# A change to a kernel

A Trainium2 kernel in raw Bass. Each change is traced through the code before it is run; then its result is given, and at the end why.

## The inputs

From the reference program:

~~~python
D_MODEL = 1024
BATCH = 1
SEQ = 1024
DEPTH = 1
N_MIXERS = 4
GROUP_W = D_MODEL // N_MIXERS
D_MIX = N_MIXERS * GROUP_W
NORM_EPS = 1e-6
POOL_WINDOWS = (2, 4, 8, 16)
POOL_CG = GROUP_W // 4
HEAD_DIM = 64
ATT_HEADS = GROUP_W // HEAD_DIM
ATT_KV_HEADS = 2
ATT_WINDOW = 128
ATT_BLOCK = 128
CONV_W = 3
RWKV_HEAD = 64
RWKV_HEADS = GROUP_W // RWKV_HEAD
LORA_W = 32
LORA_A = 32
LORA_V = 32
LORA_G = 64
RWKV_GN_EPS = 64e-5
N_A = GROUP_W
N_B = (ATT_HEADS + 2 * ATT_KV_HEADS) * HEAD_DIM
N_C = 3 * GROUP_W
N_D = 3 * GROUP_W + LORA_W + LORA_A + LORA_G
N_IN = N_A + N_B + N_C + N_D
N_GROUPS = 4
EXP_PER_GROUP = 8
N_EXPERTS = N_GROUPS * EXP_PER_GROUP
TOP_K_IN_GROUP = 2
D_EXPERT = 128
kernel_name = 'hybrid_parallel_heads_hmoe'
~~~

The reference program's inputs, by name, type and shape:

~~~text
x: float32 [1, 1024, 1024]
c: float32 [1, 1024]
w_ada: float32 [1, 1024, 6144]
b_ada: float32 [1, 6144]
norm1_g: float32 [1, 1024]
norm2_g: float32 [1, 1024]
w_in: float32 [1, 1024, 2432]
w_out: float32 [1, 1024, 1024]
pool_w: float32 [1, 4, 64, 64]
pool_scale: float32 [1, 256]
attn_sinks: float32 [1, 4]
conv_w: float32 [1, 3, 256]
rwkv_mu: float32 [1, 896]
rwkv_w0: float32 [1, 256]
rwkv_w2: float32 [1, 32, 256]
rwkv_a0: float32 [1, 256]
rwkv_a2: float32 [1, 32, 256]
rwkv_g2: float32 [1, 64, 256]
rwkv_k_k: float32 [1, 256]
rwkv_k_a: float32 [1, 256]
rwkv_r_k: float32 [1, 256]
rwkv_ln_g: float32 [1, 256]
rwkv_ln_b: float32 [1, 256]
rwkv_v0: float32 [0, 256]
rwkv_v1: float32 [0, 256, 32]
rwkv_v2: float32 [0, 32, 256]
moe_w_grp: float32 [1, 1024, 4]
moe_b_grp: float32 [1, 4]
moe_w_exp: float32 [1, 1024, 32]
moe_b_exp: float32 [1, 32]
moe_w_gate: float32 [1, 32, 1024, 128]
moe_w_up: float32 [1, 32, 1024, 128]
moe_w_down: float32 [1, 32, 128, 1024]
final_g: float32 [1024]
~~~

## The kernel

This version passes the check below. Parts that the changes do not touch are left out, as marked.

~~~python
# ... lines 1 to 4 stand in the diff
F32 = mybir.dt.float32
I32 = mybir.dt.int32
U32 = mybir.dt.uint32
ALU = mybir.AluOpType
ACT = mybir.ActivationFunctionType
AX = mybir.AxisListType
ds = bass.ds
P = 128
D = 1024
T = 1024
KD = D // P
NT = T // P
HD = 64
CH = 64
PAD = 16
TW = T + PAD
EPS = 1e-6
# ... lines 22 to 34 left out
ORDER = [B_Q, B_Q + 1, B_KEY, B_VAL, B_POOL, B_POOL + 1, *range(B_BG, NB), *range(B_R, B_POOL)]
# ... lines 36 to 38 left out
COL_POOL, COL_ATT, COL_CONV, COL_RWKV = 0, 256, 768, 1536
ZB = 7
R_ADA, R_G1, R_G2, R_MU, R_W0, R_A0, R_KK, R_KA, R_RK, R_LNG, R_LNB, R_PS, R_CW, NR = \
# ... lines 42 to 47 stand in the diff
    return (3, 5, 7, 8)[m]
class Chain:
    def __init__(self, eng, sem):
        self.eng, self.sem, self.base, self.n, self.loop = eng, sem, 0, 0, None
    def at(self):
        return self.base + self.n if self.loop is None else self.loop[0] * self.loop[1] + (self.base + self.n)
# ... lines 54 to 56 left out
    def wait(self):
        self.eng.wait_ge(self.sem, self.at())
    def step(self, ins):
        self.note(ins)
        self.wait()
    def enter(self, reg, per):
        self.base, self.n, self.loop = self.base + self.n, 0, (reg, per)
# ... lines 64 to 66 left out
        self.base, self.n, self.loop = self.base + per * turns, 0, None
def build(nc, w, out):
    ctx = ExitStack()
    with ctx:
        def sb(name, shape, dt=F32):
            return ctx.enter_context(nc.sbuf_tensor(name, shape, dt))
        def sem(name):
            return ctx.enter_context(nc.semaphore(name))
        PS = [ctx.enter_context(nc.psum_tensor(f"bank{i}", [P, 512], F32)) for i in range(8)]
        xn2_d = nc.dram_tensor("xn2_d", [T, D], F32, kind="Internal")
        y_d = nc.dram_tensor("y_d", [2 * T, D], F32, kind="Internal")
        REG_P = sb("REG_P", [P, NB * TW])
        REG_W = sb("REG_W", [P, 15360])
        REG_Y = sb("REG_Y", [P, 8192])
# ... lines 81 to 88 left out
        hT, o = area(REG_W, 0, KD, T)
        A_ATT = o
        xsq, o = area(REG_W, o, 2, D)
        xin, _ = area(REG_Y, 0, NT, D)
        A_WIN = 15360 - 2 * KD * P
        win, _ = area(REG_W, A_WIN, 2, KD, P)
        ada, _ = area(REG_P, 0, 4, KD, 512)
# ... lines 96 to 107 left out
        acc, o = area(REG_P, 4 * KD * 512, 4, 512)
# ... lines 109 to 154 left out
        x1, o = area(REG_P, 0, NT, D)
        xn2, o = area(REG_P, o, 2, D)
# ... lines 157 to 163 left out
        for reg, at in places:
# ... lines 165 to 174 left out
        fg, o = area(REG_Y, o, D)
# ... lines 176 to 198 left out
        yab = [area(REG_W, j * 2 * D, 2, D)[0] for j in range(NT - 1)] + [area(REG_P, NT * D, 2, D)[0]]
        ident = sb("ident", [P, P])
# ... lines 201 to 213 left out
        mhalf = sb("mhalf", [P, 8])
        prow = sb("prow", [NR, P])
        pc = sb("pc", [P, NR])
# ... lines 217 to 221 left out
        cc = sb("cc", [P, KD])
        ct = sb("ct", [P, KD])
        mod = sb("mod", [P, 48])
        s1 = sb("s1", [P, KD])
        s2 = sb("s2", [P, KD])
        hp = sb("hp", [P, 8])
        brk = sb("brk", [P, 2, P])
# ... lines 229 to 236 stand in the diff
        sm = sb("sm", [P, 4])
        rd = sb("rd", [P, 4])
        nrm = sb("nrm", [P, 8])
        nrp = sb("nrp", [P, 8])
        nrT = sb("nrT", [8, P])
        S = sb("S", [P, 5, 2, HD])
# ... lines 243 to 253 left out
        def mskb():
            return msk[:, :, :].rearrange("p a t -> p (a t)").unsqueeze(1).to_broadcast([P, 4, 2 * CH])
        def identb(n):
            return identq[:, :].unsqueeze(1).to_broadcast([P, n, CH])
        v = {n: w[n] for n in w}
        xd = v["x"].rearrange("b t d -> (b t) d")
# ... lines 260 to 266 stand in the diff
                 "w_go w_tanh w_lora w_th w_tha w_sg w_gg w_L w_exp w_sq w_ss w_nrm w_nrp w_nrt w_nrT w_nrb w_nbu "
                 "w_ops w_tok w_tka w_abp w_ab w_akp w_ak w_bl w_x1 w_xp w_xa w_xta w_t1p w_t1 w_x2p w_x2t w_w1p w_w1 w_uzp w_uz "
                 "w_rgp w_G w_re w_pre w_hp w_S w_yp w_y w_mean w_yc w_bonp w_bon w_yT "
                 "wo_ld xr_ld op_ps op_x1 op_xn op_tp op_ta op_td op_lg op_lgd "
# ... lines 271 to 273 left out
                 "rt_c rt_e1 rt_e2 rt_oh f_go ov_go f_x2 f_o").split()
        s = {n: sem(n) for n in names}
        s_ada = [sem(f"ld_ada{i}") for i in range(4)]
# ... lines 277 to 284 left out
        ada_v = v["w_ada"].rearrange("l (p k) n -> (l p) k n", k=KD)
# ... lines 286 to 291 left out
        def _(sp):
            def row(n, r, k):
                return sp.dma_start(prow[r:r + k, :], v[n])
            sp.dma_start(cc[:, :], v["c"].rearrange("b (p k) -> (b p) k", k=KD)).then_inc(s["ld_c"], 16)
            def load_ada(b):
                sp.dma_start(ada[:, b], ada_v[:, :, b * 512:(b + 1) * 512]).then_inc(s_ada[b], 16)
# ... lines 298 to 314 stand in the diff
                    for n in range(2):
                        c0 = COL_ATT + (b - B_Q + 2 * n) * HD
                        sp.dma_start(win[:, u, :, n * HD:(n + 1) * HD], win_v[:, :, c0:c0 + HD]).then_inc(s_win[u], 16)
# ... lines 318 to 331 left out
            sp.wait_ge(s["const_ready"], 1)
# ... lines 333 to 338 left out
            sp.dma_start(sink[:, :], v["attn_sinks"].to_broadcast([P, 4])).then_inc(s["ld_misc"], 16)
            sp.dma_start(rbias[:, 0:GROUPS], v["moe_b_grp"].to_broadcast([P, GROUPS])).then_inc(s["ld_misc"], 16)
            sp.dma_start(rbias[:, GROUPS:], v["moe_b_exp"].to_broadcast([P, E])).then_inc(s["ld_misc"], 16)
            sp.dma_start(wr[:, :, 0:GROUPS], v["moe_w_grp"].rearrange("l (k p) n -> (l p) k n", p=P)).then_inc(s["ld_misc"], 16)
            sp.dma_start(wr[:, :, GROUPS:], v["moe_w_exp"].rearrange("l (k p) n -> (l p) k n", p=P)).then_inc(s["ld_misc"], 16)
            for i in range(2):
                sp.dma_start(gtb[:, i], v["b_ada"][:, (2 + 3 * i) * D:(3 + 3 * i) * D].to_broadcast([P, D])).then_inc(s["ld_misc"], 16)
            sp.wait_ge(s["acc_ready"], 4)
            for i in range(2, NB):
                sp.wait_ge(s["proj_ps"], i - 1)
                load_win(i)
                for h in range(2 * (i - 4), 2 * (i - 4) + 2) if 4 <= i < 12 else ():
                    if h >= 2:
                        sp.wait_ge(s["acb_ready"], h - 1)
                    sp.dma_start(adb[:, h % 2], ada_v[:, :, 2048 + h * 256:2304 + h * 256]).then_inc(s_ada[h % 2], 16)
# ... lines 354 to 357 left out
            for j in range(NT):
                sp.dma_start(x1[:, j], xd[j * P:(j + 1) * P, :]).then_inc(s["xr_ld"], 16)
            def load_expert(u, e, done):
                for dst, src in ((wg, wg_v), (wu, wu_v), (wd, wd_v)):
                    if isinstance(e, int):
                        sp.dma_start(dst[u], src[:, e]).then_inc(done, 16)
                    else:
                        sp.dma_start(dst[u].unsqueeze(1), src[:, ds(e, 1)]).then_inc(done, 16)
            for e in range(5):
                load_expert(e, e, s_w[e])
            for j in range(NT):
                sp.wait_ge(s["op_xn"], j + 1)
                sp.dma_start(xn2_d[j * P:(j + 1) * P, :], xn2[:, j % 2]).then_inc(s_st[j % 2], 16)
# ... lines 371 to 373 left out
            sp.dma_start(fg, v["final_g"].rearrange("(o n) -> o n", o=1).to_broadcast([P, D])).then_inc(s["xr_ld"], 16)
# ... lines 375 to 388 left out
            for j in range(NT):
                for n in range(2):
                    sp.dma_start(yab[j][:, n], y_d[n * T + j * P:n * T + (j + 1) * P, :]).then_inc(s_w[j], 16)
            for j in range(NT):
                sp.wait_ge(s["f_o"], j + 1)
                sp.dma_start(outd[j * P:(j + 1) * P, :], yab[j][:, 0]).then_inc(s_fo, 16)
            sp.wait_ge(s_fo, 16 * NT)
        @block.gpsimd
        def _(gp):
            ch = Chain(gp, s["chain_pool"])
            def keep(o_, in_, pattern, base, cm, op=ALU.is_ge, fill=0.0):
                ch.step(gp.affine_select(out=o_, in_=in_, compare_op=op, fill=fill, base=base, pattern=pattern,
                                         channel_multiplier=cm))
            ch.note(gp.memset(ident[:, :], 0.0))
# ... lines 403 to 405 left out
            keep(ident[:, :], ident[:, :], [[-1, P]], 0, 1, ALU.not_equal, 1.0)
            ch.note(gp.memset(bones[0:64, 0:64], 1.0))
            ch.step(gp.memset(bones[64:P, 64:P], 1.0))
            gp.memset(mhalf[:, :], -0.5).then_inc(s["const_ready"], 1)
            gp.wait_ge(s["const_ready"], 1)
# ... lines 411 to 420 stand in the diff
            ch.step(gp.memset(lmf, 0.0))
            for l in range(6):
# ... lines 423 to 427 left out
            for c in range(2):
# ... lines 429 to 431 left out
                ch.step(gp.tensor_copy(identq[rr, :], ident[rr, rr]))
            ch.step(gp.iota(disti, pattern=[[1, 2 * P]], base=-P, channel_multiplier=-1))
# ... lines 434 to 450 left out
            gp.wait_ge(s["sh_ps"], 1)
# ... lines 452 to 458 left out
            for c in range(2):
                u = pT[:, B_POOL + c]
                src, dst, steps = u, pm1, 2 + 2 * c
                for n in range(steps):
# ... lines 463 to 470 left out
                    src, dst = dst, (pm2 if dst is pm1 else pm1)
# ... lines 472 to 487 left out
            def turn(m):
                for l in range(1, 6):
# ... lines 490 to 493 left out
                    gp.tensor_tensor(bl[:, l % 2], ab[:, :, 0, :], lmask[:, l:l + 1, :].to_broadcast([P, 8, CH]), ALU.mult)\
# ... lines 495 to 499 left out
            norm_power(front_norm(0))
            for m in range(TURNS):
# ... lines 502 to 508 stand in the diff
            gp.wait_ge(s_st[0], 16 * NT // 2)
            gp.wait_ge(s_st[1], 16 * NT // 2)
# ... lines 511 to 515 left out
            def pause():
                ch.note(gp.tensor_tensor(junk[:, :], mhalf[:, 0:1], mhalf[:, 0:1], ALU.mult))
# ... lines 518 to 563 left out
                gp.wait_ge(s["ov_sc"], i * 16 + 16)
                gather_overflow(i + (E + 1))
                gp.sem_inc(s["ov_go"], 1)
# ... lines 567 to 573 stand in the diff
                return pe.matmul(o_, l, r, start=start, stop=stop, skip_group_check=True)
            def columns(out_, sums, n):
                for q in range(n):
                    last = mm(out_[:, q:q + 1], sums[:, q * P:(q + 1) * P], ones[:, 0:1])
                return last
# ... lines 579 to 609 stand in the diff
            def shift_columns():
                for b in range(2):
                    pe.wait_ge(s["acc_ready"], b + 3)
                    last = columns(PS[7][:, 4 * b:4 * b + 4], acc[:, b], 4)
                last.then_inc(s["sh_ps"], 1)
            def shifted_out(i):
                pe.wait_ge(s["sh_ready"], 1)
                for k in range(KD):
                    last = mm(PS[6 - i][:, 0:1], win[:, i, k, :], mod[:, M_SH1 + k:M_SH1 + k + 1], k == 0, k == KD - 1)
                last.then_inc(s["proj_ps"], 1)
            def second_block():
                pe.wait_ge(s_win[1], 32)
                for k in range(KD):
# ... lines 623 to 626 left out
                    for h in range(2):
                        last = mm(PS[2 + h][:, :], win[:, 1, k, :], hT[:, k, h * 512:(h + 1) * 512], k == 0, k == KD - 1)
                    last.then_inc(s["proj_k"], 1)
                shifted_out(1)
            def project(par, loads, done, mid=None, shifted=False):
                pe.wait_ge(s_win[par], loads)
                if done is not None:
                    pe.wait_ge(s["proj_act"], done)
                    pe.wait_ge(s["proj_dve"], done)
                for k in range(KD):
# ... lines 637 to 643 stand in the diff
            def scores(nb):
                first = isinstance(nb, int) and nb == 0
                k0 = 1 if first else 0
                ks = slice(nb * P + (PAD - P * (1 - k0)), nb * P + PAD + P) if isinstance(nb, int) else \
# ... lines 648 to 652 left out
                for h in range(4):
                    last = mm(PS[4 + h // 2][:, (h % 2) * 256 + k0 * P:(h % 2) * 256 + 256], qz[:, h, :], pT[:, B_KEY, ks])
# ... lines 655 to 660 left out
            def flip_probs(nb, par, nxt=True):
                k0 = 1 if isinstance(nb, int) and nb == 0 else 0
# ... lines 663 to 670 left out
            def outputs(nb, par):
                k0 = 1 if isinstance(nb, int) and nb == 0 else 0
# ... lines 673 to 700 left out
            def beside(g, u, gates):
# ... lines 702 to 762 left out
            def norm_flip(k):
                pe.wait_ge(s["w_nrp"], k)
                pe.transpose(PS[4][0:8, P:2 * P], nrp[:, :], ident[:, :]).then_inc(s["w_nrt"], 1)
# ... lines 766 to 775 left out
            def mean_sums(m):
# ... lines 777 to 779 left out
                mm(PS[5][:, :], bones[:, :], yb.rearrange("p a t -> p (a t)")).then_inc(s["w_mean"], 1)
# ... lines 781 to 786 left out
            def pairs(left, m, done):
                for n in range(2):
                    for hh in range(2):
                        at = (n * 2 + hh) * P
                        for c, q in ((0, 0), (1, 1), (1, 0), (0, 1)):
# ... lines 792 to 794 left out
                            if n == 1 and hh == 1 and (c, q) in ((1, 0), (0, 1)):
                                last.then_inc(s[done], 1)
# ... lines 797 to 801 left out
            def turn(m):
# ... lines 803 to 867 left out
                for n in range(2):
                    for hh in range(2):
                        at = (n * 2 + hh) * HD
# ... lines 871 to 879 left out
                for n in range(2):
                    for hh in range(2):
                        at = (n * 2 + hh) * HD
# ... lines 883 to 892 left out
                for c in range(2):
                    wait("w_G", 2, c + 1)
                    wait("w_re", 2, c + 1)
                    for n in range(2):
                        for h in range(4):
                            i, at = n * 4 + h, (n * 2 + h // 2) * HD
# ... lines 899 to 905 left out
                for n in range(2):
                    for c in range(2):
# ... lines 908 to 910 left out
                        for h in range(4):
                            at = (n * 2 + h // 2) * HD
                            last = mm(PS[2 + c][hb(h), at:at + HD], G[hb(h), n, c, h // 2, :], S[hb(h), i % 5, h // 2, :], False, True)
                        last.then_inc(s["w_hp"], 1)
                        for h in range(4):
                            at = (n * 2 + h // 2) * HD
# ... lines 917 to 943 left out
            for j in range(NT):
                if j + 1 < NT:
                    out_main(j + 1)
                pe.wait_ge(s["op_xn"], j + 1)
# ... lines 948 to 964 left out
            mm(PS[7][:, 256:256 + NT * E], ones[:, :], flat).then_inc(s["rt_pos"], 1)
# ... lines 966 to 1011 left out
        def _(act):
            def fn(o_, i_, f=ACT.Copy, **kw):
                return act.activation(o_, i_, f, **kw)
            act.wait_ge(s["ld_c"], 16)
            fn(ct[:, :], cc[:, :], ACT.Tanh, scale=0.5).then_inc(s["silu_t"], 1)
# ... lines 1017 to 1040 stand in the diff
                    pT[:, ds(blk, 1), PAD:PAD + 512].rearrange("p o t -> p (o t)")
                if blk is None and i in MIXED:
                    b = ORDER[i]
                    fn(dst, PS[2 * par][:, :], scale=om[:, b:b + 1]).then_inc(s["proj_act"], 1)
                else:
                    fn(dst, PS[2 * par][:, :]).then_inc(s["proj_act"], 1)
            def queries(nb):
                first = isinstance(nb, int) and nb == 0
                k0 = 1 if first else 0
                tok = slice(nb * P + PAD, nb * P + PAD + P) if isinstance(nb, int) else ds(nb * P + PAD, P)
                at = slice(nb * P + PAD - P * (1 - k0), nb * P + PAD + P) if isinstance(nb, int) else ds(nb * P + (PAD - P), 2 * P)
# ... lines 1052 to 1057 left out
                fn(vs[:, k0 * P:], pT[:, B_VAL, at]).then_inc(s["att_q"], 1)
            def values(nb, par):
                k0 = 1 if isinstance(nb, int) and nb == 0 else 0
                act.wait_ge(s["att_vps"], nb + 1)
                fn(vt[:, par, k0:, :], PS[6][:, k0 * P:256].rearrange("p (a b) -> p a b", b=P)).then_inc(s["att_v"], 1)
            def exps(nb, par):
                k0 = 1 if isinstance(nb, int) and nb == 0 else 0
# ... lines 1065 to 1067 left out
                fn(es[:, :], es[:, :], ACT.Exp).then_inc(s["att_p"], 1)
            def flipped(nb):
                k0 = 1 if isinstance(nb, int) and nb == 0 else 0
# ... lines 1071 to 1074 left out
            for i in range(2):
                act.wait_ge(s["b0_ready"], i + 1)
                fn(pT[:, ORDER[i], PAD:PAD + 512], PS[2 * i][:, :], ACT.Identity, bias=b0[:, i:i + 1]).then_inc(s["proj_act"], 1)
# ... lines 1078 to 1099 left out
            for i in range(4):
                c, h = i // 2, i % 2
                act.wait_ge(s["pool_ps"], c + 1)
                fn(yT[:, c, h * 512:(h + 1) * 512], PS[6 + h][:, :], scale=pc[:, R_PS + c:R_PS + c + 1]).then_inc(s["pool_y"], 1)
# ... lines 1104 to 1107 left out
            def squash(m):
# ... lines 1109 to 1115 left out
                fn(lt[64:128, :], z6[64:128, :], ACT.Tanh, scale=0.5).then_inc(s["w_tanh"], 1)
                for p in range(2):
                    last = fn(sq[:, p], pT[:, B_K + p, PAD + m * W2:PAD + (m + 1) * W2], ACT.Square,
                              scale=pc[:, R_KK + p:R_KK + p + 1])
                last.then_inc(s["w_sq"], 1)
            def rates(m):
                for i, (dst, done) in enumerate(((lw, "w_th"), (aa, "w_tha"))):
                    act.wait_ge(s["w_lora"], 3 * m + i + 1)
                    for p in range(2):
                        last = fn(dst[:, p], PS[6 + i][:, p * W2:(p + 1) * W2], ACT.Tanh, scale=0.5,
                                  bias=hp[:, 2 * i + p:2 * i + p + 1])
                    last.then_inc(s[done], 1)
            def out_gate(m):
                act.wait_ge(s["w_lora"], 3 * m + 3)
                fn(gg[:, m % 3].rearrange("p a t -> p (a t)"), PS[7][:, :]).then_inc(s["w_gg"], 1)
            def decays(m):
# ... lines 1132 to 1134 left out
                fn(iP, Lc, ACT.Exp, scale=-1.0).then_inc(s["w_exp"], 1)
            def squares(m):
                act.wait_ge(s["w_yc"], m + 1)
                fn(sqt, yb, ACT.Square).then_inc(s["w_sq"], 1)
            def turn(m):
# ... lines 1140 to 1142 left out
                for i, (dst, bank) in enumerate(((bt, 2), (kt, 3), (vt_, 2))):
                    wait("w_tok", 4, i + 1)
                    fn(dst.rearrange("p n d -> p (n d)"), PS[bank][:, :]).then_inc(s["w_tka"], 1)
                wait("w_tok", 4, 4)
                fn(wk[:, :, 1, :], PS[3][:, :].rearrange("p (i d) -> p i d", d=HD)).then_inc(s["w_tka"], 1)
                for n in range(2):
                    wait("w_xp", 2, n + 1)
                    fn(xx[:, 4 * n:4 * n + 4, :], PS[2 + n][:, 0:256].rearrange("p (h t) -> p h t", h=4)).then_inc(s["w_xa"], 1)
# ... lines 1151 to 1153 left out
                fn(wk[:, :, 0, :], PS[6][:, :].rearrange("p (i d) -> p i d", d=HD)).then_inc(s["w_w1"], 1)
# ... lines 1155 to 1169 left out
                for n in range(2):
                    wait("w_uzp", 2, n + 1)
                    fn(uz[:, 4 * n:4 * n + 4].rearrange("p h a d -> p (h a d)"), PS[n][:, :], scale=-1.0).then_inc(s["w_uz"], 1)
                if more:
                    decays(m + 1)
                for i in range(4):
                    n, c = i // 2, i % 2
                    wait("w_hp", 4, i + 1)
                    for p in range(2):
                        at = (n * 2 + p) * HD
                        last = fn(S[:, (4 * m + i + 1) % 5, p, :], PS[2 + c][:, at:at + HD], scale=pend[:, m % 2, p, i:i + 1])
                    last.then_inc(s["w_S"], 1)
                    if n == 1:
                        wait("w_yp", 2, c + 1)
                        fn(yb.rearrange("p q (n c t) -> p n q c t", n=2, c=2)[:, :, :, c, :],
# ... lines 1185 to 1192 left out
            def modulated(dst, j, count, tr, done, bank=4):
                act.wait_ge(s[tr], count)
                for k in range(4):
                    last = fn(dst[:, k, :], PS[bank][:, k * P:(k + 1) * P], ACT.Identity, scale=s2[:, k:k + 1],
                              bias=mod[:, M_SH2 + k:M_SH2 + k + 1])
# ... lines 1198 to 1204 stand in the diff
            act.wait_ge(s["rt_e1"], 2)
            fn(small["e2"], small["e2"], ACT.Exp).then_inc(s["rt_e2"], 1)
            act.wait_ge(s["rt_n"], 1)
# ... lines 1208 to 1212 left out
            def hidden(e, par, pre="m_", free=True):
# ... lines 1214 to 1216 left out
                fn(th[:, par, :], PS[2 + par][:, 0:P], ACT.Tanh, scale=0.5).then_inc(s[pre + "th"], 1)
# ... lines 1218 to 1223 left out
            n_ov = act.value_load(idy[0:1, 0:1], min_val=1, max_val=OVT)
            with act.Fori(0, n_ov) as i:
                modulated(xt[:, 0], 0, i + (E + 1), "m_tx", "m_xa", 0)
# ... lines 1227 to 1235 stand in the diff
            tt, ts, stt = dve.tensor_tensor, dve.tensor_scalar, dve.scalar_tensor_tensor
            def flat3(ap):
                return ap.rearrange("p a t -> p (a t)")
            dve.wait_ge(s["ld_c"], 16)
# ... lines 1240 to 1277 stand in the diff
            ch.note(ts(hp[:, 0:4], pc[:, R_W0:R_W0 + 4], 0.5, None, ALU.mult))
            ch.note(ts(hp[:, 4:6], pc[:, R_KA:R_KA + 2], 0.5, None, ALU.mult))
            ch.note(ts(hp[:, 6:8], pc[:, R_KA:R_KA + 2], -0.5, 1.0, ALU.mult, ALU.add))
# ... lines 1281 to 1302 stand in the diff
            dve.wait_ge(s["sh_ps"], 1)
            tt(mod[:, 0:8], PS[7][:, 0:8], pc[:, 0:8], ALU.add).then_inc(s["sh_ready"], 1)
# ... lines 1305 to 1311 stand in the diff
            dve.wait_ge(s["sel_ready"], 1)
            dve.reciprocal(rc16[:, :, :], rc16[:, :, :]).then_inc(s["rt_c"], 1)
            def projected(i, par, blk=None):
                dve.wait_ge(s["proj_ps"], i + 1)
                dst = pT[:, ORDER[i], PAD + 512:PAD + 1024] if blk is None else \
                    pT[:, ds(blk, 1), PAD + 512:PAD + 1024].rearrange("p o t -> p (o t)")
                if blk is not None or i not in MIXED:
                    dve.tensor_copy(dst, PS[2 * par + 1][:, :]).then_inc(s["proj_dve"], 1)
                    return
                b = ORDER[i]
                mu = pc[:, R_MU + b:R_MU + b + 1]
                ch.step(ts(dst, PS[2 * par + 1][:, :], om[:, b:b + 1], None, ALU.mult))
# ... lines 1324 to 1326 left out
                stt(hi, PS[2 * par + 1][:, 0:511], mu, hi, ALU.mult, ALU.add).then_inc(s["proj_dve"], 1)
# ... lines 1328 to 1331 left out
            def softmax(nb, par):
                k0 = 1 if isinstance(nb, int) and nb == 0 else 0
# ... lines 1334 to 1342 left out
                ts(nm[:, :], mx[:, :], -1.0, None, ALU.mult).then_inc(s["att_nm"], 1)
# ... lines 1344 to 1349 left out
            def flipped(nb):
                k0 = 1 if isinstance(nb, int) and nb == 0 else 0
# ... lines 1352 to 1354 left out
            dve.wait_ge(s["ss_ready"], NT)
            dve.wait_ge(s["hT_tr"], NT)
# ... lines 1357 to 1360 left out
            for i in range(2):
                dve.wait_ge(s["b0_ready"], i + 1)
                ts(pT[:, ORDER[i], PAD + 512:PAD + 1024], PS[2 * i + 1][:, :], b0[:, i:i + 1], None, ALU.add).then_inc(s["proj_dve"], 1)
# ... lines 1364 to 1366 left out
            def half_blocks(n, loads):
                if not isinstance(n, int) or n >= 1:
                    dve.wait_ge(s["mod2_ps"], n)
                for par in range(2):
                    dve.wait_ge(s_ada[par], loads)
                    summed(acb[:, par], adb[:, par], "acb_ready")
            def gate_columns(n):
                dve.wait_ge(s["mod2_ps"], n + 1)
                dst = gtb[:, n // 6, (n % 2) * 512:(n % 2 + 1) * 512]
                tt(dst, dst, PS[6][:, :], ALU.add).then_inc(s["mod2_ready"], 1)
            def mod_columns(n):
                dve.wait_ge(s["mod2_ps"], n + 1)
                tt(mod[:, ds(n * 4 + 16, 4)], PS[6][:, 0:4], pc[:, ds(n * 4 + 16, 4)], ALU.add).then_inc(s["mod2_ready"], 1)
# ... lines 1380 to 1423 left out
            def sigmoid(m):
                dve.wait_ge(s["w_tanh"], m + 1)
                ts(lt[64:128, :], lt[64:128, :], 0.5, 0.5, ALU.mult, ALU.add).then_inc(s["w_sg"], 1)
            def norm_scale(k, a, b, op0, op1):
                dve.wait_ge(s["w_ss"], k)
                ts(nrm[:, :], PS[4][:, 0:8], a, b, op0, op1).then_inc(s["w_nrm"], 1)
# ... lines 1430 to 1463 left out
            def centred(m):
                dve.wait_ge(s["w_mean"], m + 1)
                stt(flat3(yb), PS[5][:, :], -1.0 / HD, flat3(yb), ALU.mult, ALU.add).then_inc(s["w_yc"], 1)
# ... lines 1467 to 1476 left out
            def turn(m):
# ... lines 1478 to 1516 left out
                for c in range(2):
                    wait("w_rgp", 2, c + 1)
                    tt(G[:, :, c].rearrange("p n q d -> p n q d"), PS[2 + c][:, 256:512].rearrange("p (n q d) -> p n q d", n=2, q=2),
                       identq[:, :].unsqueeze(1).unsqueeze(1).to_broadcast([P, 2, 2, CH]), ALU.add).then_inc(s["w_G"], 1)
# ... lines 1521 to 1545 left out
            def modulated(dst, count, tr, done, bank=5):
                dve.wait_ge(s[tr], count)
                for k in range(4, KD):
                    last = ts(dst[:, k, :], PS[bank][:, (k - 4) * P:(k - 3) * P], s2[:, k:k + 1],
                              mod[:, M_SH2 + k:M_SH2 + k + 1], ALU.mult, ALU.add)
                last.then_inc(s[done], 1)
            for j in range(NT):
                dve.wait_ge(s["op_ps"], j + 1)
                if j >= 2:
                    dve.wait_ge(s_st[j % 2], 16 * (j // 2))
                for h in range(2):
                    ch.note(tt(xn2[:, j % 2, h * 512:(h + 1) * 512], PS[2 * (j % 2) + h][:, :], gtb[:, 0, h * 512:(h + 1) * 512],
# ... lines 1558 to 1566 stand in the diff
            dve.wait_ge(s["op_lgd"], NT)
            q = small
            def b3(ap, n):
                return ap.unsqueeze(2).to_broadcast([P, NT, n])
            def row3(ap, n):
                return ap.unsqueeze(1).to_broadcast([P, NT, n])
            L = lg[:, :, 0:GROUPS]
            X = lg[:, :, GROUPS:]
            def pick(vals, n, top, where, hot):
# ... lines 1576 to 1578 left out
                ch.step(ts(key, key, -64.0, 64.0, ALU.mult, ALU.add))
# ... lines 1580 to 1598 left out
            ch.step(dve.tensor_reduce(q["gp"], rt["gb"], AX.X, ALU.add))
# ... lines 1600 to 1620 left out
            ts(idy[:, 0:1], rt["ci"][:, E - 1:E], 1.0, None, ALU.max).then_inc(s["rt_n"], 1)
            sides = [(rt["oh1"], q["i1"], q["g1"], q["q1"], q["b1"], q["c1"], rt["tmp"]),
                     (rt["oh2"], q["i2"], q["g2"], q["q2"], q["b2"], q["c2"], rt["ky"])]
            def step(f):
                for n, side in enumerate(sides):
                    ch.note(f(n, *side))
                ch.wait()
# ... lines 1628 to 1647 left out
            for c in range(4):
                r = slice(4 * c, 4 * c + 4)
                tt(lanes[:, r], i128.unsqueeze(1).to_broadcast([P, 4, CAP]),
                   tif[:, 1, r].unsqueeze(2).to_broadcast([P, 4, CAP]), ALU.is_equal).then_inc(s["rt_hot"], 1)
# ... lines 1652 to 1666 left out
            def hidden(e, par, pre="m_", free=True):
# ... lines 1668 to 1671 left out
                stt(ac[:, par, :], a1[:, par, :], 0.5, PS[2 + par][:, P:2 * P], ALU.mult, ALU.mult).then_inc(s[pre + "act"], 1)
# ... lines 1673 to 1696 left out
            def sums(j):
                dve.wait_ge(s_w[j], 48 * (E // RING) + 32)
                ch.step(tt(x1[:, j], x1[:, j], yab[j][:, 0], ALU.add))
                tt(x1[:, j], x1[:, j], yab[j][:, 1], ALU.add).then_inc(s["f_x2"], 1)
# ... lines 1701 to 1712 stand in the diff
def kernel(**inputs):
    import numpy as _np
    import concourse.bacc as _bacc
    from concourse import mybir as _mybir
    from concourse.bass_utils import run_bass_kernel_spmd as _run
# ... lines 1718 to 1723 left out
    out = nc.dram_tensor("out_dram", (1, T, D), F32, kind="ExternalOutput").ap()
# ... lines 1725 to 1727 left out
~~~

## The check

Each version is built for the chip and then run in the instruction-level simulator with its race detector on. The run must end, and the outputs must be finite and agree with the reference within bounds. A version can fail by a data race, a semaphore race, a deadlock, NaN or inf, wrong values, a read of memory that it has not written, or a refusal by the build. The simulator fills memory that was never written with NaN and refuses most reads of bytes that still belong to an earlier tile.

## Change 1, to the kernel above

~~~diff
--- before.py
+++ after.py
@@ -1,4 +1,5 @@
 from contextlib import ExitStack
+import math
 import numpy as np
 import concourse.bass as bass
 from concourse import mybir
@@ -42,6 +43,8 @@
     0, 48, 56, 64, 71, 73, 75, 77, 79, 81, 83, 85, 87, 93
 M_SH1, M_SC1, M_GT1, M_SH2, M_SC2, M_GT2 = 0, 8, 16, 24, 32, 40
 TURNS = NT // 2
+ROOT = 1.0 / math.isqrt(D)
+assert math.isqrt(D) ** 2 == D
 def front_norm(m):
     return (1, 2, 4, 6)[m]
 def tail_norm(m):
@@ -229,8 +232,8 @@
         gtb = sb("gtb", [P, 2, D])
         diag = sb("diag", [P, 2, P])
         b0 = sb("b0", [P, 2])
-        ss = sb("ss", [P, 2])
-        rs = sb("rs", [P, 2])
+        ss = sb("ss", [P, 3, NT])
+        rs = sb("rs", [P, 3, NT])
         mx = sb("mx", [P, 4])
         nm = sb("nm", [P, 4])
         es = sb("es", [P, 4])
@@ -260,7 +263,7 @@
         outd = out.rearrange("b t d -> (b t) d")
         names = ("ld_c ld_prm ld_misc const_ready sel_ready chain_pool chain_dve  "
                  "prm_t prm_ready silu_t mod1_ps mod1_ready mod2_ps mod2_ready "
-                 "ss_ready ms_ready rstd_ready xn_ready hT_tr hT_act hT_dve sh_ps sh_ready b0_ready "
+                 "ss_ready ld_ada3h rstd_ready xn_ready hT_tr hT_lo hT_hi sh_ps sh_ready b0_ready "
                  "proj_k proj_ps proj_act proj_dve pad_ready acc_ready acb_ready "
                  "att_q att_qk att_vps att_v  att_nm att_p att_pn att_tp att_tpa att_tpd att_o att_y "
                  "pool_d pool_ps pool_y conv_y  "
@@ -298,17 +301,18 @@
             def load_x(j):
                 sp.dma_start(xin[:, 2 * j:2 * j + 2], xd[2 * j * P:2 * (j + 1) * P, :].rearrange("(n p) d -> p n d", p=P))                    .then_inc(s_x[j], 16)
             load_x(0)
+            load_x(1)
             load_ada(2)
-            load_x(1)
+            load_x(2)
             rows = [("b_ada", R_ADA, 48), ("norm1_g", R_G1, 8), ("norm2_g", R_G2, 8), ("rwkv_mu", R_MU, 7),
                     ("rwkv_w0", R_W0, 2), ("rwkv_a0", R_A0, 2), ("rwkv_k_k", R_KK, 2), ("rwkv_k_a", R_KA, 2),
                     ("rwkv_r_k", R_RK, 2), ("rwkv_ln_g", R_LNG, 2), ("rwkv_ln_b", R_LNB, 2), ("pool_scale", R_PS, 2)]
             for name, r, k in rows:
                 sp.dma_start(prow[r:r + k, :], v[name].rearrange("l (r n) -> (l r) n", n=P)).then_inc(s["ld_prm"], 16)
             sp.dma_start(prow[R_CW:R_CW + 6, :], v["conv_w"].rearrange("l c (r n) -> (l c r) n", n=P)).then_inc(s["ld_prm"], 16)
-            load_ada(3)
-            load_x(2)
             load_x(3)
+            sp.dma_start(ada[:, 3, 0:4], ada_v[:, 0:4, 3 * 512:4 * 512]).then_inc(s_ada[3], 16)
+            sp.dma_start(ada[:, 3, 4:8], ada_v[:, 4:8, 3 * 512:4 * 512]).then_inc(s["ld_ada3h"], 16)
             def load_win(i):
                 b, u = ORDER[i], i % 2
                 if B_Q <= b < B_KEY:
@@ -411,10 +415,18 @@
             def power(out_, in_, n, ready, done, count):
                 gp.wait_ge(s[ready], count)
                 gp.tensor_tensor(out_, in_, mhalf[:, 0:n], ALU.pow).then_inc(s[done], 1)
-            def rstd(j):
-                power(rs[:, j % 2:j % 2 + 1], ss[:, j % 2:j % 2 + 1], 1, "ms_ready", "rstd_ready", j + 1)
+            def rstd(j, phase):
+                gp.wait_ge(s["ss_ready"], phase * NT + j + 1)
+                sj = ss[:, phase, j:j + 1]
+                ch.step(gp.tensor_scalar(sj, sj, EPS, None, ALU.add))
+                gp.tensor_tensor(rs[:, phase, j:j + 1], sj, mhalf[:, 0:1], ALU.pow).then_inc(s["rstd_ready"], 1)
             for j in range(NT):
-                rstd(j)
+                rstd(j, 0)
+                gp.wait_ge(s["rstd_ready"], j + 1)
+                if j >= 2:
+                    gp.wait_ge(s["hT_tr"], j - 1)
+                gp.affine_select(out=diag[:, j % 2], in_=rs[:, 0, j:j + 1].to_broadcast([P, P]), compare_op=ALU.is_equal,
+                                 fill=0.0, base=0, pattern=[[-1, P]], channel_multiplier=1).then_inc(s["xn_ready"], 1)
             keep(tri[:, :], ones[:, :], [[1, P]], -1, -1)
             keep(mskf[:, 1, :], ones[:, :], [[1, P]], 0, -1)
             ch.step(gp.tensor_copy(mskf[:, 0, :], tri[:, :]))
@@ -502,7 +514,7 @@
                 turn(m)
             norm_power(tail_norm(TURNS - 1))
             for j in range(NT):
-                power(rs[:, j % 2:j % 2 + 1], ss[:, j % 2:j % 2 + 1], 1, "ms_ready", "rstd_ready", NT + j + 1)
+                rstd(j, 1)
             gp.wait_ge(s["op_ps"], NT)
             ch.step(gp.memset(xg, 0.0))
             gp.wait_ge(s["rt_ld"], 1)
@@ -567,7 +579,7 @@
             gp.wait_ge(s_sc[1], 16 * E // 2)
             gp.sem_inc(s["f_go"], 1)
             for j in range(NT):
-                power(rs[:, j % 2:j % 2 + 1], ss[:, j % 2:j % 2 + 1], 1, "ms_ready", "rstd_ready", 2 * NT + j + 1)
+                rstd(j, 2)
         @block.tensor
         def _(pe):
             def mm(o_, l, r, start=True, stop=True):
@@ -579,31 +591,34 @@
             def x_columns(j):
                 pe.wait_ge(s["xn_ready"], j + 1)
                 if j >= 2:
-                    pe.wait_ge(s["hT_act"], j - 1)
-                    pe.wait_ge(s["hT_dve"], j - 1)
+                    pe.wait_ge(s["hT_lo"], j - 1)
+                    pe.wait_ge(s["hT_hi"], j - 1)
                 for k in range(KD):
                     last = mm(PS[2 * (j % 2) + k // 4][:, (k % 4) * P:(k % 4 + 1) * P], xin[:, j, k * P:(k + 1) * P],
                               diag[:, j % 2, :])
                 last.then_inc(s["hT_tr"], 1)
             pe.wait_ge(s["const_ready"], 1)
-            for j in range(4):
+            for j in range(5):
                 x_columns(j)
             pe.wait_ge(s["ld_prm"], 16 * 13)
             pe.transpose(PS[7][:, 0:NR], prow[:, :], ident[0:NR, 0:NR]).then_inc(s["prm_t"], 1)
             pe.wait_ge(s["acc_ready"], 1)
             columns(PS[6][:, 8:12], acc[:, 2], 4)
-            x_columns(4)
-            x_columns(5)
+            for j in range(5, NT):
+                x_columns(j)
+            pe.wait_ge(s["ld_ada3h"], 16)
+            for q in range(4):
+                for k in range(KD - 2, KD):
+                    last = mm(PS[6][:, 16 + q:17 + q], ada[:, 3, k, q * P:(q + 1) * P], cc[:, k:k + 1], k == KD - 2, k == KD - 1)
+            last.then_inc(s["mod1_ps"], 1)
             pe.wait_ge(s["acc_ready"], 2)
             columns(PS[6][:, 12:16], acc[:, 3], 4).then_inc(s["mod1_ps"], 1)
-            x_columns(6)
-            x_columns(7)
             def first_block():
                 pe.wait_ge(s_win[0], 32)
-                pe.wait_ge(s["hT_act"], NT)
-                pe.wait_ge(s["hT_dve"], NT)
+                pe.wait_ge(s["hT_lo"], NT)
+                pe.wait_ge(s["hT_hi"], NT)
                 for k in range(KD):
-                    pe.wait_ge(s["hT_act" if k % 2 else "hT_dve"], NT + k // 2 + 1)
+                    pe.wait_ge(s["hT_lo" if k % 2 else "hT_hi"], NT + k // 2 + 1)
                     for h in range(2):
                         last = mm(PS[h][:, :], win[:, 0, k, :], hT[:, k, h * 512:(h + 1) * 512], k == 0, k == KD - 1)
                     last.then_inc(s["proj_k"], 1)
@@ -637,7 +652,7 @@
                     if k == KD // 2 and mid is not None:
                         mid()
                     if shifted:
-                        pe.wait_ge(s["hT_act" if k % 2 else "hT_dve"], NT + KD // 2 + k // 2 + 1)
+                        pe.wait_ge(s["hT_lo" if k % 2 else "hT_hi"], NT + KD // 2 + k // 2 + 1)
                     for h in range(2):
                         last = mm(PS[2 * par + h][:, :], win[:, par, k, :], hT[:, k, h * 512:(h + 1) * 512], k == 0, k == KD - 1)
                 last.then_inc(s["proj_ps"], 1)
@@ -1017,24 +1032,28 @@
             def square(j):
                 act.wait_ge(s_x[j // 2], 16)
                 if j >= 2:
-                    act.wait_ge(s["rstd_ready"], j - 1)
-                fn(xsq[:, j % 2], xin[:, j], ACT.Square, accum_out=ss[:, j % 2:j % 2 + 1]).then_inc(s["ss_ready"], 1)
+                    act.wait_ge(s["ss_ready"], j - 1)
+                fn(xsq[:, j % 2], xin[:, j], ACT.Square, scale=ROOT, accum_out=ss[:, 0, j:j + 1]).then_inc(s["ss_ready"], 1)
             square(0)
             square(1)
             for j in range(NT):
                 if j + 2 < NT:
                     square(j + 2)
                 act.wait_ge(s["hT_tr"], j + 1)
-                fn(hT[:, 0:4, j * P:(j + 1) * P], PS[2 * (j % 2)][:, :].rearrange("p (k t) -> p k t", k=4)).then_inc(s["hT_act"], 1)
+                fn(hT[:, 0:4, j * P:(j + 1) * P], PS[2 * (j % 2)][:, :].rearrange("p (k t) -> p k t", k=4)).then_inc(s["hT_lo"], 1)
+                if j >= NT - 2:
+                    act.wait_ge(s["hT_hi"], j)
+                    fn(hT[:, 4:8, j * P:(j + 1) * P], PS[2 * (j % 2) + 1][:, :].rearrange("p (k t) -> p k t", k=4))\
+                        .then_inc(s["hT_hi"], 1)
             act.wait_ge(s["mod1_ready"], 1)
-            act.wait_ge(s["hT_act"], NT)
-            act.wait_ge(s["hT_dve"], NT)
+            act.wait_ge(s["hT_lo"], NT)
+            act.wait_ge(s["hT_hi"], NT)
             for k in range(1, KD, 2):
-                fn(hT[:, k], hT[:, k], scale=s1[:, k:k + 1]).then_inc(s["hT_act"], 1)
+                fn(hT[:, k], hT[:, k], scale=s1[:, k:k + 1]).then_inc(s["hT_lo"], 1)
             act.wait_ge(s["sh_ready"], 1)
             for k in range(1, KD, 2):
                 act.wait_ge(s["proj_k"], KD + k + 1)
-                fn(hT[:, k], hT[:, k], ACT.Identity, bias=mod[:, M_SH1 + k:M_SH1 + k + 1]).then_inc(s["hT_act"], 1)
+                fn(hT[:, k], hT[:, k], ACT.Identity, bias=mod[:, M_SH1 + k:M_SH1 + k + 1]).then_inc(s["hT_lo"], 1)
             def projected(i, par, blk=None):
                 act.wait_ge(s["proj_ps"], i + 1)
                 dst = pT[:, ORDER[i], PAD:PAD + 512] if blk is None else \
@@ -1198,7 +1217,7 @@
                 last.then_inc(s[done], 1)
             for j in range(NT):
                 act.wait_ge(s["op_x1"], j + 1)
-                fn(xn2[:, j % 2], x1[:, j], ACT.Square, accum_out=ss[:, j % 2:j % 2 + 1]).then_inc(s["ss_ready"], 1)
+                fn(xn2[:, j % 2], x1[:, j], ACT.Square, scale=ROOT, accum_out=ss[:, 1, j:j + 1]).then_inc(s["ss_ready"], 1)
                 modulated(h2T, j, j + 1, "op_tp", "op_ta")
             act.wait_ge(s["rt_e1"], 1)
             fn(rt["gb"], rt["ga"], ACT.Exp).then_inc(s["rt_e2"], 1)
@@ -1227,9 +1246,7 @@
                 hidden(i + E, 0, free=False)
             for j in range(NT):
                 act.wait_ge(s["f_x2"], j + 1)
-                if j >= 2:
-                    act.wait_ge(s["rstd_ready"], 2 * NT + j - 1)
-                fn(yab[j][:, 1], x1[:, j], ACT.Square, accum_out=ss[:, j % 2:j % 2 + 1]).then_inc(s["ss_ready"], 1)
+                fn(yab[j][:, 1], x1[:, j], ACT.Square, scale=ROOT, accum_out=ss[:, 2, j:j + 1]).then_inc(s["ss_ready"], 1)
         @block.vector
         def _(dve):
             ch = Chain(dve, s["chain_dve"])
@@ -1240,38 +1257,30 @@
             dve.wait_ge(s["silu_t"], 1)
             ch.step(ts(ct[:, :], ct[:, :], 0.5, 0.5, ALU.mult, ALU.add))
             ch.step(tt(cc[:, :], cc[:, :], ct[:, :], ALU.mult))
-            def mean_square(j, phase):
-                dve.wait_ge(s["ss_ready"], phase * NT + j + 1)
-                ts(ss[:, j % 2:j % 2 + 1], ss[:, j % 2:j % 2 + 1], 1.0 / D, EPS, ALU.mult, ALU.add).then_inc(s["ms_ready"], 1)
-            def scaled(j):
-                mean_square(j, 0)
-                dve.wait_ge(s["rstd_ready"], j + 1)
-                if j >= 2:
-                    dve.wait_ge(s["hT_tr"], j - 1)
-                ts(diag[:, j % 2], ident[:, :], rs[:, j % 2:j % 2 + 1], None, ALU.mult).then_inc(s["xn_ready"], 1)
             def columns(j):
                 dve.wait_ge(s["hT_tr"], j + 1)
                 dve.tensor_copy(hT[:, 4:8, j * P:(j + 1) * P], PS[2 * (j % 2) + 1][:, :].rearrange("p (k t) -> p k t", k=4))\
-                    .then_inc(s["hT_dve"], 1)
-            def summed(dst, src, done, beside=()):
-                ch.step(ts(dst, src[:, 0], cc[:, 0:1], None, ALU.mult))
-                for k in range(1, KD):
-                    for at, f in beside:
-                        if at == k:
-                            f()
-                    last = stt(dst, src[:, k], cc[:, k:k + 1], dst, ALU.mult, ALU.add)
-                    if k < KD - 1:
-                        ch.step(last)
-                last.then_inc(s[done], 1)
-            dve.wait_ge(s["const_ready"], 1)
-            scaled(0)
-            scaled(1)
+                    .then_inc(s["hT_hi"], 1)
+            def summed(dst, src, done, k0=0, k1=KD):
+                for k in range(k0, k1):
+                    if k == 0:
+                        ch.step(ts(dst, src[:, 0], cc[:, 0:1], None, ALU.mult))
+                    else:
+                        last = stt(dst, src[:, k], cc[:, k:k + 1], dst, ALU.mult, ALU.add)
+                        if k < KD - 1:
+                            ch.step(last)
+                        else:
+                            last.then_inc(s[done], 1)
             columns(0)
+            dve.wait_ge(s_ada[2], 16)
+            summed(acc[:, 2], ada[:, 2], "acc_ready", 0, 2)
             columns(1)
-            dve.wait_ge(s_ada[2], 16)
-            summed(acc[:, 2], ada[:, 2], "acc_ready", [(4, lambda: scaled(2)), (6, lambda: scaled(3))])
+            summed(acc[:, 2], ada[:, 2], "acc_ready", 2, 4)
             columns(2)
+            summed(acc[:, 2], ada[:, 2], "acc_ready", 4, 6)
             columns(3)
+            summed(acc[:, 2], ada[:, 2], "acc_ready", 6, 8)
+            columns(4)
             dve.wait_ge(s["prm_t"], 1)
             dve.tensor_copy(pc[:, :], PS[7][:, 0:NR]).then_inc(s["prm_ready"], 1)
             dve.wait_ge(s["prm_ready"], 1)
@@ -1281,22 +1290,22 @@
             ch.note(ts(om[:, :], pc[:, R_MU:R_MU + ZB], -1.0, 1.0, ALU.mult, ALU.add))
             for p in range(2):
                 ch.note(ts(brk[:, p, :], bones[:, :], pc[:, R_RK + p:R_RK + p + 1], None, ALU.mult))
+            columns(5)
             dve.wait_ge(s_ada[3], 16)
-            summed(acc[:, 3], ada[:, 3], "acc_ready", [(4, lambda: scaled(4)), (6, lambda: scaled(5))])
-            columns(4)
-            columns(5)
-            scaled(6)
-            scaled(7)
-            columns(6)
+            summed(acc[:, 3], ada[:, 3], "acc_ready", 0, 4)
+            dve.wait_ge(s["ld_ada3h"], 16)
+            summed(acc[:, 3], ada[:, 3], "acc_ready", 4, 5)
+            stt(acc[:, 3], ada[:, 3, 5], cc[:, 5:6], acc[:, 3], ALU.mult, ALU.add).then_inc(s["acc_ready"], 1)
             dve.wait_ge(s["mod1_ps"], 1)
+            ch.step(tt(pc[:, 12:16], PS[6][:, 16:20], pc[:, 12:16], ALU.add))
+            dve.wait_ge(s["mod1_ps"], 2)
             ch.step(tt(mod[:, 8:16], PS[6][:, 8:16], pc[:, 8:16], ALU.add))
             stt(s1[:, :], mod[:, M_SC1:M_SC1 + 8], 1.0, pc[:, R_G1:R_G1 + 8], ALU.add, ALU.mult).then_inc(s["mod1_ready"], 1)
-            columns(7)
             dve.wait_ge(s["mod1_ready"], 1)
-            dve.wait_ge(s["hT_act"], NT)
-            dve.wait_ge(s["hT_dve"], NT)
+            dve.wait_ge(s["hT_lo"], NT)
+            dve.wait_ge(s["hT_hi"], NT)
             for k in range(0, KD, 2):
-                ts(hT[:, k], hT[:, k], s1[:, k:k + 1], None, ALU.mult).then_inc(s["hT_dve"], 1)
+                ts(hT[:, k], hT[:, k], s1[:, k:k + 1], None, ALU.mult).then_inc(s["hT_hi"], 1)
             for b in range(2):
                 dve.wait_ge(s_ada[b], 16)
                 summed(acc[:, b], ada[:, b], "acc_ready")
@@ -1305,7 +1314,7 @@
             dve.wait_ge(s["sh_ready"], 1)
             for k in range(0, KD, 2):
                 dve.wait_ge(s["proj_k"], KD + k + 1)
-                ts(hT[:, k], hT[:, k], mod[:, M_SH1 + k:M_SH1 + k + 1], None, ALU.add).then_inc(s["hT_dve"], 1)
+                ts(hT[:, k], hT[:, k], mod[:, M_SH1 + k:M_SH1 + k + 1], None, ALU.add).then_inc(s["hT_hi"], 1)
             for n in range(2):
                 dve.wait_ge(s["proj_ps"], n + 1)
                 dve.tensor_copy(b0[:, n:n + 1], PS[6 - n][:, 0:1]).then_inc(s["b0_ready"], 1)
@@ -1558,9 +1567,8 @@
                                ALU.mult))
                 ch.wait()
                 tt(x1[:, j], x1[:, j], xn2[:, j % 2], ALU.add).then_inc(s["op_x1"], 1)
-                mean_square(j, 1)
                 dve.wait_ge(s["rstd_ready"], NT + j + 1)
-                ts(xn2[:, j % 2], x1[:, j], rs[:, j % 2:j % 2 + 1], None, ALU.mult).then_inc(s["op_xn"], 1)
+                ts(xn2[:, j % 2], x1[:, j], rs[:, 1, j:j + 1], None, ALU.mult).then_inc(s["op_xn"], 1)
                 modulated(h2T, j + 1, "op_tp", "op_td")
                 dve.wait_ge(s["op_lg"], j + 1)
                 tt(lg[:, j], PS[6][:, 0:GROUPS + E], rbias[:, :], ALU.add).then_inc(s["op_lgd"], 1)
@@ -1701,12 +1709,11 @@
             sums(0)
             sums(1)
             for j in range(NT):
-                mean_square(j, 2)
                 if j + 2 < NT:
                     sums(j + 2)
                 dve.wait_ge(s["rstd_ready"], 2 * NT + j + 1)
                 dve.wait_ge(s["f_x2"], j + 1)
-                stt(yab[j][:, 0], x1[:, j], rs[:, j % 2:j % 2 + 1], fg, ALU.mult, ALU.mult).then_inc(s["f_o"], 1)
+                stt(yab[j][:, 0], x1[:, j], rs[:, 2, j:j + 1], fg, ALU.mult, ALU.mult).then_inc(s["f_o"], 1)
 _INS = ["x", "c", "w_ada", "b_ada", "norm1_g", "norm2_g", "w_in", "w_out", "pool_w", "pool_scale", "attn_sinks", "conv_w",
         "rwkv_mu", "rwkv_w0", "rwkv_w2", "rwkv_a0", "rwkv_a2", "rwkv_g2", "rwkv_k_k", "rwkv_k_a", "rwkv_r_k", "rwkv_ln_g",
         "rwkv_ln_b", "moe_w_grp", "moe_b_grp", "moe_w_exp", "moe_b_exp", "moe_w_gate", "moe_w_up", "moe_w_down", "final_g"]
~~~

### Trace

1. The hunks in order.
 - Header and `ROOT`: adds `math` and `ROOT = 1/32` for D = 1024.
 - Buffers: `ss` and `rs` grow from [P,2] to [P,3,NT].
 - Names: `ms_ready` becomes `ld_ada3h`; `hT_act`/`hT_dve` become `hT_lo`/`hT_hi`.
 - SP: reorders loads; `ada[:, 3]` arrives in two halves, k 0..3 on `s_ada[3]` and k 4..7 on `ld_ada3h`.
 - Pool: `rstd(j, phase)` adds EPS, takes the power, and in phase 0 builds `diag` by `affine_select`.
 - PE: five early `x_columns`, then 5..7; k = 6, 7 of block 3 go to `PS[6][:, 16:20]`; `mod1_ps` now reaches 2.
 - ACT: squares take `scale=ROOT`; high halves of hT for j = 6, 7 move to ACT.
 - DVE: `scaled` and `mean_square` go; `summed` is cut in pieces; `pc[:, 12:16]` receives `PS[6][:, 16:20]`.
 - Phases 1 and 2: use `rs[:, 1, j]` and `rs[:, 2, j]`.

2. Mean square. `Square` of x/32 summed over 1024 values gives the mean. Pool waits `ss_ready >= phase*8+j+1`: 1 for the first, 16 for the last of phase 1, 24 for the last of phase 2. The EPS add is a `ch.step`, so it completes before the pow reads `sj`. Each j has its own column, so dropping the `rstd_ready` waits in ACT leaves no slot reuse. `xsq[:, j % 2]` is rewritten at j after `ss_ready >= j-1`, which covers square j-2. This closes.

3. Is `diag` built correctly and in order? The affine value is p - i; `is_equal` keeps rs on the diagonal and puts 0 elsewhere. Pool waits `rstd_ready >= j+1` before reading rs, and `hT_tr >= j-1` before reusing slot j % 2: at j = 2 that is 1, at j = 7 it is 6. PE's `xn_ready >= j+1` orders its read. Operands are in SBUF, which Pool may use.

4. DVE lost `wait_ge(const_ready)`. Does `brk` read `bones` unordered? DVE first waits `prm_t`, incremented by PE after PE waited `const_ready >= 1`. Pool increments that after the chain step covering the `bones` memsets. The order survives transitively.

5. `hT_hi` has two incrementing engines. DVE brings it to 6 with `columns(0)`..`columns(5)`. ACT at j = 6 waits 6 and makes 7; at j = 7 it waits 7 and makes 8. DVE's next increment follows its wait for 8. PE's waits are 1 at j = 2, 4 at j = 5 and 6 at j = 7; each value has one ordered source. ACT evacuates bank 1 at j = 6 and bank 3 at j = 7, both after `hT_tr`; PE has no further `x_columns` into them before `first_block` waits for 8.

6. Can the interleaving deadlock? PE reaches `x_columns(4)` needing `hT_hi >= 3`, supplied by `columns(2)` between pieces 2..4 and 4..6. `acc_ready` 1 comes from piece 6..8, which needs only `s_ada[2]` and earlier columns. `columns(4)` needs `x_columns(4)`, issued before PE's `acc_ready` wait. `columns(5)` follows `prm_t` on DVE, and PE gives `prm_t` before `x_columns(5)`. No cycle appears.

7. The split reduction of block 3. DVE sums k = 0..3 after `s_ada[3]`, k = 4 after `ld_ada3h`, then k = 5 with `acc_ready` becoming 2. The k = 4 step waits for completion before k = 5 reads acc. PE sums k = 6, 7 for q = 0..3, contracting 128 partitions against `cc[:, k:k+1]`. `cc` is settled before `acc_ready` 1. Output columns 16..19 are added to `pc[:, 12:16]`, and columns 12..15 hold the rest. All eight k are counted once. Blocks 0 and 1 bring `acc_ready` to 3 and 4 as before.

8. The start flags in bank 6. Each q group closes before the next starts, and `columns` uses complete groups. The Trainium skill's PSUM page says a first matmul clears bits, not data, so columns 8..11 and 16..19 keep their values.

9. Who may touch bank 6 at once? DVE runs:
 `stt(acc[:, 3], ...).then_inc(s["acc_ready"], 1)`
 `dve.wait_ge(s["mod1_ps"], 1)`
 `ch.step(tt(pc[:, 12:16], PS[6][:, 16:20], pc[:, 12:16], ALU.add))`
 PE runs the k = 6, 7 matmuls with `.then_inc(s["mod1_ps"], 1)`, then
 `pe.wait_ge(s["acc_ready"], 2)`
 `columns(PS[6][:, 12:16], acc[:, 3], 4).then_inc(s["mod1_ps"], 1)`.
 Does anything order the DVE read against the second set of PE writes? `acc_ready` 2 comes from the stt before the read, so PE need not wait for the read. `mod1_ps` 1 comes before the later writes, so DVE need not wait for them. With `acc_ready` = 2 and `mod1_ps` = 1, both are released together. The bytes are disjoint, columns 16..19 read and 12..15 written, but both lie in bank 6 over all 128 partitions.

10. Does disjointness rescue step 9? The skill's PSUM page says a TensorE write and a VectorE read in the same bank and quadrant collide even at disjoint columns, and that guards must be by bank. The wait for `mod1_ps >= 2` stands after the read and protects only the read of `PS[6][:, 8:16]`. The former code read bank 6 only after both `columns` sets. The conflict therefore stays open.

11. Remaining phases. In phase 1 ACT squares into `xn2` after `op_x1`, and DVE overwrites it after `rstd_ready >= 8+j+1`, which implies that square. In phase 2 each `yab[j]` is separate and x1 is only read. PE's read of `ada[:, 3]` ends before `mod1_ps` 1, which DVE awaits before giving `acc_ready` 4, so later reuse is ordered. Growth of `ss` and `rs` is 176 bytes per partition.

12. Weighing. Arithmetic, semaphore counts and reuse close. The one open place is the unordered pair on bank 6 in steps 9 and 10, met early in the run. It would pass only if the detector compares bytes instead of banks. The forecast is a PSUM bank conflict between PE's `columns(PS[6][:, 12:16], ...)` and DVE's read of `PS[6][:, 16:20]`.

Verdict before the run: it fails with a data race (chance of passing: 36 in 100).

### Result

The version failed with a data race.

~~~text
PsumBankConflict: PSUM bank conflict (core 0): PE WRITE(bank6) and the earlier DVE READ(bank6) both use PSUM bank 6, partitions 0-31, and nothing orders them: the earlier instruction is DVE instruction #30 and engine PE is only synchronized with DVE instructions through #29.
Prior Instruction I-6614 : DVE TensorTensor wait:S[mod1_ps]>=1 out=[dt.float32@pc_set+12:[[93, 128], [1, 4]]] in=[dt.float32@bank6_set+16:[[512, 128], [1, 4]], dt.float32@pc_set+12:[[93, 128], [1, 4]]] op=AluOpType.add  update:S[chain_dve]++1
Current Instruction I-1248 :  PE Matmult wait:S[acc_ready]>=2 out=[dt.float32@bank6_set+12:[[512, 128], [1, 1]]] in=[dt.float32@ones_set:[[128, 128], [1, 1]], dt.float32@REG_P_set+17920:[[19760, 128], [1, 128]]] start_tensor_calc=True stop_tensor_calc=True tile_size=(128, 128) tile_position=(0, 0) 
~~~

## Trying a fix

Step 9 found this pair. DVE TensorTensor I-6614, released at `mod1_ps>=1`, reads `bank6` from +16; PE Matmult I-1248, released at `acc_ready>=2`, writes +12. PE is synchronized through DVE #29 only, and the read is #30. The read must follow both sets of PE writes, so it needs `mod1_ps>=2`.

~~~diff
--- before.py
+++ after.py
@@ -1297,7 +1297,6 @@
             summed(acc[:, 3], ada[:, 3], "acc_ready", 4, 5)
             stt(acc[:, 3], ada[:, 3, 5], cc[:, 5:6], acc[:, 3], ALU.mult, ALU.add).then_inc(s["acc_ready"], 1)
-            dve.wait_ge(s["mod1_ps"], 1)
+            dve.wait_ge(s["mod1_ps"], 2)
             ch.step(tt(pc[:, 12:16], PS[6][:, 16:20], pc[:, 12:16], ALU.add))
-            dve.wait_ge(s["mod1_ps"], 2)
             ch.step(tt(mod[:, 8:16], PS[6][:, 8:16], pc[:, 8:16], ALU.add))
             stt(s1[:, :], mod[:, M_SC1:M_SC1 + 8], 1.0, pc[:, R_G1:R_G1 + 8], ALU.add, ALU.mult).then_inc(s["mod1_ready"], 1)
~~~

PE's last write to columns 12..15 raises `mod1_ps` to 2, so both DVE reads of bank 6 now follow every earlier PE write there. No deadlock arises: `acc_ready` 2 is given before the DVE wait. The next printed PE write to the bank, in `shifted_out(0)`, waits for `sh_ready`, which DVE gives later. No buffer or count changes. The remaining risk is a fault in the reordered front that the early stop hid. Chance of passing: 86 in 100.

The patched version passed the check.

The pass confirms that the read of `PS[6][:, 16:20]`, placed after `mod1_ps` 2, no longer conflicts; the patched version was not run on a chip. This cures the fault and gives up the overlap of that add with the column sums. One word of the cause is too strong: "The read must follow both sets of PE writes". A PE wait for the read, or another free bank for the partial sums, would also do.

## Why change 1 failed

The deciding rule, from the message and the Trainium skill's PSUM page, is that accesses by two engines to one bank and quadrant need an order even when their columns are disjoint. Before the change, DVE's first read of these column sums waited for `mod1_ps` 1, which PE gave only with the last `columns` set.

A chip could be harmed as well: that page reports `PSUM_COLLISION` with status 1004 and wrong read data when a TensorE write and a VectorE read overlap in one bank and quadrant. Whether these short accesses would coincide in time was not run.

The trace in hindsight. The forecast of the trace was right, and steps 9 and 10 decided it.

In step 11 the words "x1 is only read" are false for phase 2: DVE's `sums(j)` writes `x1[:, j]` there. ACT's wait for `f_x2` orders its square after those writes, so no fault follows.

Step 12 left open whether the detector compares bytes instead of banks; the result settles that it reports disjoint columns of one bank. Steps 5 to 8 named no fault. The patched version passed, so the split sum and the two incrementers of `hT_hi` passed the check there.

To carry over. When a change adds a partial result in a PSUM bank that another engine still has to write, check that the new read is ordered against every write by that engine to the same bank and 32-partition quadrant, not only against the writes of the columns it reads.
